# A change to a kernel

A Trainium2 kernel in Tile for eight cores. Each change is traced through the code before it is run; then its result is given, and at the end why.

## The inputs

From the reference program:

~~~python
D_MODEL = 2048
BATCH = 1
SEQ = 256
DEPTH = 1
GRID_W = 64
NA_HEADS = 8
NA_HEAD_DIM = 128
NA_WIDTH = NA_HEADS * NA_HEAD_DIM
NA_MAX_ROWS = 8
NA_COLS = 16
S5_GROUP = 16
S5_GROUPS = 64
S5_WIDTH = S5_GROUP * S5_GROUPS
S5_STATE = 64
D_FF = 256 * (-(-8 * D_MODEL // (3 * 256)))
IN_COLS = 3 * NA_WIDTH + S5_WIDTH + 2 * D_MODEL
LN_EPS = 1e-5
DEEPNORM_ALPHA = (2.0 * DEPTH) ** 0.25
DEEPNORM_BETA = (8.0 * DEPTH) ** -0.25
kernel_name = "hybrid_natten_s5_gated_deepnorm"
_drawn_inputs = setup_float32
def setup_float32(seed: int = 0) -> dict:
    key = jax.random.key(0)
    ks = jax.random.split(key, 32)
    f32 = jnp.float32
    L = DEPTH
    nrm = lambda k, shape, sc: jax.random.normal(k, shape, f32) * sc
    n = jnp.arange(S5_STATE, dtype=f32)
    return {
        "x": nrm(ks[0], (BATCH, SEQ, D_MODEL), 1.0),
        "w_in": nrm(ks[1], (L, D_MODEL, IN_COLS), D_MODEL ** -0.5),
        "b_gate": nrm(ks[2], (L, 2 * D_MODEL), 0.02),
        "na_rpb": nrm(ks[3], (L, NA_HEADS, 2 * NA_MAX_ROWS - 1, 2 * NA_COLS - 1), 0.1),
        "w_na_out": nrm(ks[4], (L, NA_WIDTH, D_MODEL), NA_WIDTH ** -0.5),
        "s5_a_re": -0.5 + nrm(ks[5], (L, 2, S5_GROUPS, S5_STATE), 0.01),
        "s5_a_im": math.pi * n + nrm(ks[6], (L, 2, S5_GROUPS, S5_STATE), 0.01),
        "s5_log_dt": jax.random.uniform(ks[7], (L, 2, S5_GROUPS), f32, math.log(1e-3), math.log(1e-1)),
        "s5_b_re": nrm(ks[8], (L, 2, S5_GROUPS, S5_STATE, S5_GROUP), (2 * S5_GROUP) ** -0.5),
        "s5_b_im": nrm(ks[9], (L, 2, S5_GROUPS, S5_STATE, S5_GROUP), (2 * S5_GROUP) ** -0.5),
        "s5_c_re": nrm(ks[10], (L, 2, S5_GROUPS, S5_GROUP, S5_STATE), (2 * S5_STATE) ** -0.5),
        "s5_c_im": nrm(ks[11], (L, 2, S5_GROUPS, S5_GROUP, S5_STATE), (2 * S5_STATE) ** -0.5),
        "s5_d": nrm(ks[12], (L, S5_GROUPS, S5_GROUP), 1.0),
        "w_glu": nrm(ks[13], (L, S5_WIDTH, S5_WIDTH), S5_WIDTH ** -0.5),
        "b_glu": nrm(ks[14], (L, S5_WIDTH), 0.02),
        "w_s5_out": nrm(ks[15], (L, S5_WIDTH, D_MODEL), S5_WIDTH ** -0.5),
        "w_out": nrm(ks[16], (L, D_MODEL, D_MODEL), DEEPNORM_BETA * D_MODEL ** -0.5),
        "ln1_g": 1.0 + nrm(ks[17], (L, D_MODEL), 0.02),
        "ln1_b": nrm(ks[18], (L, D_MODEL), 0.02),
        "w_ffn_gate": nrm(ks[19], (L, D_MODEL, D_FF), D_MODEL ** -0.5),
        "w_ffn_up": nrm(ks[20], (L, D_MODEL, D_FF), D_MODEL ** -0.5),
        "w_ffn_down": nrm(ks[21], (L, D_FF, D_MODEL), DEEPNORM_BETA * D_FF ** -0.5),
        "ln2_g": 1.0 + nrm(ks[22], (L, D_MODEL), 0.02),
        "ln2_b": nrm(ks[23], (L, D_MODEL), 0.02),
    }
def setup_float32(seed=0):
    import zlib
    import numpy as np
    out = dict(_drawn_inputs(seed))
    spreads = {}
    factors = {'b_gate': 52.792,
     'na_rpb': 8.0,
     's5_a_re': 64.0,
     's5_a_im': 60.592,
     's5_log_dt': 62.0,
     's5_b_re': 64.0,
     's5_b_im': 64.0,
     's5_c_re': 64.0,
     's5_c_im': 64.0,
     'b_glu': 56.612,
     'ln1_g': 2.712,
     'ln1_b': 2.726,
     'ln2_g': 8.015,
     'ln2_b': 8.153}
    for name, (base, spread) in spreads.items():
        noise = np.random.default_rng([zlib.crc32(name.encode()), seed]).standard_normal(out[name].shape)
        drawn = base * np.exp(spread * noise) if base else spread * noise
        out[name] = __import__('jax').numpy.asarray(drawn.astype(out[name].dtype))
    for name, factor in factors.items():
        out[name] = (out[name] * factor).astype(out[name].dtype)
    return out
def setup_inputs():
    return {k: jnp.asarray(v).astype(jnp.bfloat16) for k, v in setup_float32(0).items()}
~~~

## The kernel

This version passes the check below. Parts that the changes do not touch are left out, as marked.

~~~python
import math
import concourse.bass as bass
import concourse.tile as tile
from concourse import mybir
ALL = ("core_a", "core_b", "hbm")
BF = mybir.dt.bfloat16
F32 = mybir.dt.float32
I32 = mybir.dt.int32
AF = mybir.ActivationFunctionType
OP = mybir.AluOpType
ALPHA = 2.0 ** 0.25
EPS = 1e-5
PI = math.pi
MAGIC = 12582912.0
TWO_PI_HI = 6.28125
TWO_PI_LO = 2.0 * math.pi - 6.28125
def input_shard_spec():
    return {
        "na_rpb": (None, ALL, None, None),
        "w_na_out": (None, None, ALL),
        "s5_a_re": (None, None, ALL, None),
        "s5_a_im": (None, None, ALL, None),
# ... lines 23 to 36 left out
def kernel(tc, ins, outs):
    nc = tc.nc
    out = outs[0]
    V, S, G, T, Y = nc.vector, nc.scalar, nc.gpsimd, nc.tensor, nc.sync
# ... lines 41 to 43 left out
    with tc.sbuf_pool(name="base", bufs=1) as pb, tc.psum_pool(name="ps", bufs=8) as pp:
        def bank(shape, dt=F32):
            return pp.tile(shape, dt, name="bk", tag="bk")
        attA = pb.tile([128, 8, 256], BF, name="attA")
        ysA = pb.tile([128, 8, 256], BF, name="ysA")
        ys2A = pb.tile([128, 8, 256], BF, name="ys2A")
        mixA = [pb.tile([128, 8, 256], BF, name=f"mixA{i}") for i in range(2)]
        hA = [pb.tile([128, 8, 258], BF, name=f"hA{i}") for i in range(2)]
        stA = pb.tile([8, 512], F32, name="stA")
        shared = [attA, ysA, ys2A, *mixA, *hA, stA]
        state = {}
        def open_cc(tiles):
            mgr = tc.collective(replica_groups=[list(range(8))], shared_outs=[t[:] for t in tiles], sems=len(tiles))
            cc = mgr.__enter__()
            state.update(mgr=mgr, cc=cc, sems=list(cc.sems))
        def close_cc():
            state["mgr"].__exit__(None, None, None)
        def send(dst_tile, dst, src, pattern, **kw):
            sem = state["sems"].pop(0)
            inc = state["cc"].remote_dma_broadcast_einops(dst, src, remote_sem=sem, repeat=pattern, **kw)
            state["cc"].wait_inc(sem, inc, acquire=[dst_tile[:]])
        def gate(dmas, on):
            for d in dmas:
                tc.add_manual_dep(d.ins, on.ins.name, mybir.DependencyInfo(mybir.DependencyClass.Sync, mybir.DependencyReason.DATA),
                                  reason="weights queue behind the exchange")
        open_cc(shared)
        if True:
            wna = pb.tile([128, 8, 256], BF, name="wna")
            wglu = pb.tile([128, 8, 128], BF, name="wglu")
            wso = pb.tile([128, 8, 256], BF, name="wso")
            wout = pb.tile([128, 16, 256], BF, name="wout")
            wgu = pb.tile([128, 16, 1408], BF, name="wgu")
            ident = pb.tile([128, 128], BF, name="ident")
            rev = pb.tile([128, 128], BF, name="rev")
            ones = pb.tile([128, 128], BF, name="ones")
            onesf = pb.tile([8, 128], F32, name="onesf")
            epst = pb.tile([128, 1], F32, name="epst")
            xown = pb.tile([128, 2, 256], F32, name="xown")
            GA = pb.tile([128, 2, 256], BF, name="GA")
            GS = pb.tile([128, 2, 256], BF, name="GS")
            vt = pb.tile([128, 128], F32, name="vt")
            bgl = pb.tile([128, 5], F32, name="bgl")
# ... lines 86 to 90 left out
            ma = pb.tile([128, 2, 256], BF, name="ma")
            mix = [pb.tile([128, 256], BF, name=f"mix{i}") for i in range(2)]
            with tc.manual_schedule(engines={mybir.EngineType.PE, mybir.EngineType.DVE, mybir.EngineType.Activation, mybir.EngineType.Pool}), tc.sbuf_pool(name="early", bufs=1) as pe:
                wrm = pe.tile([128, 1], F32, name="wrm")
                V.memset(epst[:], EPS)
                S.activation(wrm[:], epst[:], AF.Exp)
                xtok = [pe.tile([128, 2048], BF, name=f"xtok{i}", tag=f"xt{i}") for i in range(2)]
                wu = pe.tile([128, 16, 128], BF, name="wu")
                wq = pe.tile([128, 16, 128], BF, name="wq")
                wk = pe.tile([128, 16, 128], BF, name="wk")
                wv = pe.tile([128, 16, 128], BF, name="wv")
                wga = pe.tile([128, 16, 256], BF, name="wga")
                wgs = pe.tile([128, 16, 256], BF, name="wgs")
                w_in = ins["w_in"]
                def ldw(t, c0, n, k0=0, k1=16):
                    return Y.dma_start(out=t[:, k0:k1], in_=w_in[0, k0 * 128:k1 * 128, bass.ds(pid_sp * n + c0, n)].rearrange("(k p) c -> p k c", p=128))
                arow = pe.tile([128, 128], BF, name="arow")
                V.memset(arow[:], 0.0)
                vrow = pe.tile([128, 128], BF, name="vrow")
                V.memset(vrow[:], 0.0)
                brow = pe.tile([128, 128], BF, name="brow")
                V.memset(brow[:], 0.0)
                wz = pe.tile([128, 512], BF, name="wz")
                V.memset(wz[:], 0.0)
                ldt = pe.tile([128, 8], BF, name="ldt")
                braw = [pe.tile([128, 8, 16], BF, name=f"braw{i}") for i in range(2)]
                crow = [pe.tile([128, 2, 64], BF, name=f"crow{i}") for i in range(2)]
                dcol = pe.tile([128, 1], BF, name="dcol")
                rb = pe.tile([128, 6, 64], BF, name="rb")
# ... lines 120 to 124 left out
                def ldb(E, i, d):
                    E.dma_start(out=braw[i][64 * d:64 * d + 64], in_=ins[("s5_b_re", "s5_b_im")[i]][0, d].rearrange("g s c -> s g c"))
# ... lines 127 to 132 left out
                S.dma_start(out=crow[0][:], in_=ins["s5_c_re"][0].rearrange("d g c s -> (g c) d s"))
                S.dma_start(out=crow[1][:], in_=ins["s5_c_im"][0].rearrange("d g c s -> (g c) d s"))
                ldw(wu, 3072, 128, 0, 8)
                ldw(wu, 3072, 128, 8, 16)
                ldw(wga, 4096, 256, 0, 8)
                ldw(wga, 4096, 256, 8, 16)
                ldw(wq, 0, 128)
                Y.dma_start(out=brow[0:2], in_=ins["b_gate"][0, bass.ds(pid_sp * 256, 256)].rearrange("(k p) -> k p", p=128))
                Y.dma_start(out=brow[2:4], in_=ins["b_gate"][0, bass.ds(pid_sp * 256 + 2048, 256)].rearrange("(k p) -> k p", p=128))
                Y.dma_start(out=brow[4:5], in_=ins["b_glu"][0:1, :])
                rpb = ins["na_rpb"]
                for rr in range(2):
                    base = (5 - rr) * 31 - 48
                    src = bass.AP(rpb[:].tensor, rpb[:].offset + base, [[1, 64], [31, 6], [1, 64]])
                    Y.dma_start(out=rb[64 * rr:64 * rr + 64], in_=src)
                ldw(wk, 1024, 128)
                ldw(wv, 2048, 128)
                Y.dma_start(out=wglu[:], in_=ins["w_glu"][0].rearrange("(k p) c -> p k c", p=128))
                ldw(wgs, 6144, 256, 0, 8)
                ldw(wgs, 6144, 256, 8, 16)
                Y.dma_start(out=wna[:], in_=ins["w_na_out"][0].rearrange("(k p) c -> p k c", p=128))
                Y.dma_start(out=vrow[0:16], in_=ins["ln1_g"][0].rearrange("(k p) -> k p", p=128))
                Y.dma_start(out=vrow[16:32], in_=ins["ln1_b"][0].rearrange("(k p) -> k p", p=128))
                Y.dma_start(out=vrow[32:34], in_=ins["ln1_g"][0, bass.ds(pid_sp * 256, 256)].rearrange("(k p) -> k p", p=128))
                Y.dma_start(out=vrow[34:36], in_=ins["ln1_b"][0, bass.ds(pid_sp * 256, 256)].rearrange("(k p) -> k p", p=128))
                after_ys = [Y.dma_start(out=wso[:], in_=ins["w_s5_out"][0].rearrange("(k p) c -> p k c", p=128)),
                            Y.dma_start(out=wout[:], in_=ins["w_out"][0].rearrange("(k p) c -> p k c", p=128))]
                wg_in, wu_in = ins["w_ffn_gate"][0], ins["w_ffn_up"][0]
                def ldff(w, c0, c1, o, k0=0, k1=16):
                    return Y.dma_start(out=wgu[:, k0:k1, o + c0:o + c1], in_=w[:, c0:c1].rearrange("(k p) c -> p k c", p=128)[:, k0:k1])
# ... lines 163 to 165 left out
                def warm(n, cols=512):
                    w = bank([128, 512])
                    for _ in range(n):
                        T.matmul(w[:, 0:cols], lhsT=wz[:, 0:128], rhs=wz[:, 0:cols], start=True, stop=True)
                exi = pe.tile([128, 59], I32, name="exi")
                ex = pe.tile([128, 59], F32, name="ex")
                lo, hi = slice(0, 64), slice(64, 128)
                G.iota(exi[lo, 0:8], pattern=[[-1, 8]], base=7, channel_multiplier=0)
                G.iota(exi[hi, 0:8], pattern=[[1, 8]], base=0, channel_multiplier=0)
                G.iota(exi[lo, 8:18], pattern=[[1, 10]], base=0, channel_multiplier=0)
                G.iota(exi[hi, 8:18], pattern=[[-1, 10]], base=9, channel_multiplier=0)
                G.iota(exi[lo, 19:27], pattern=[[-1, 8]], base=-1, channel_multiplier=0)
                G.iota(exi[hi, 19:27], pattern=[[1, 8]], base=-8, channel_multiplier=0)
                G.iota(exi[:, 27:59], pattern=[[8, 32]], base=0, channel_multiplier=0)
# ... lines 180 to 182 left out
                nident = pe.tile([128, 128], BF, name="nident")
                G.tensor_scalar(nident[:], ident[:], -1.0, 0.0, OP.mult, OP.add)
                r8m = pe.tile([128, 2, 8, 34], F32, name="r8m")
                G.memset(r8m[:], 0.0)
                Er = pe.tile([128, 2, 8, 34], BF, name="Er")
                Z = pe.tile([128, 2, 8, 34], BF, name="Z")
# ... lines 189 to 194 left out
                am = pe.tile([128, 2, 8], F32, name="am")
                V.tensor_copy(am[:], aps[:, 0:64].rearrange("p (a b) -> p a b", a=2)[:, :, 0:8])
                den = pe.tile([128, 8], F32, name="den")
                d2 = pe.tile([128, 2, 8], F32, name="d2")
                inv = pe.tile([128, 2, 8], F32, name="inv")
                G.tensor_tensor(d2[:], am[:], am[:], OP.mult)
                G.tensor_tensor(den[:], d2[:, 0], d2[:, 1], OP.add)
                bx = pe.tile([128, 2, 8, 16, 8], BF, name="bx", tag="bx")
                G.tensor_copy(bx[:, 0], braw[0][:].unsqueeze(3).to_broadcast([128, 8, 16, 8]))
                G.tensor_copy(bx[:, 1], braw[1][:].unsqueeze(3).to_broadcast([128, 8, 16, 8]))
                dt = pe.tile([128, 8], F32, name="dt")
                S.activation(dt[:], ldt[:], AF.Exp)
                lt = pe.tile([128, 2, 8], F32, name="lt")
                V.tensor_tensor(lt[:, 0], am[:, 0], dt[:], OP.mult)
                V.scalar_tensor_tensor(lt[:, 1], am[:, 1], 1.0 / (2 * PI), dt[:], OP.mult, OP.mult)
                mag = pe.tile([128, 8, 19], F32, name="mag")
# ... lines 211 to 213 left out
                r8 = pe.tile([128, 8], F32, name="r8")
                S.activation(r8[:], lt[:, 0], AF.Exp, scale=8.0)
                SC = 2 * PI * (1 - 1e-6)
                def turns(n, e0, name):
                    a = pe.tile([128, 8, n], F32, name="a" + name)
                    r = pe.tile([128, 8, n], F32, name="r" + name)
                    V.tensor_tensor(a[:], lt[:, 1].unsqueeze(2).to_broadcast([128, 8, n]),
                                    ex[:, e0:e0 + n].unsqueeze(1).to_broadcast([128, 8, n]), OP.mult)
                    V.tensor_scalar(r[:], a[:], MAGIC, -MAGIC, OP.add, OP.add)
                    V.tensor_tensor(a[:], a[:], r[:], OP.subtract)
                    return a, r
                aA, rA = turns(19, 8, "A")
                aB, rB = turns(32, 27, "B")
                xT = pe.tile([128, 16, 256], BF, name="xT")
                def xtr(tt, kh, ev):
                    xps = bank([128, 8, 128], BF)
                    for k in range(8):
                        T.transpose(xps[:, k], xtok[tt][:, kh * 1024 + k * 128:kh * 1024 + (k + 1) * 128], ident[:])
                    ev(xT[:, kh * 8:kh * 8 + 8, tt * 128:(tt + 1) * 128], xps[:])
                snA = pe.tile([128, 8, 19], F32, name="snA")
                rc = pe.tile([128, 8, 32], BF, name="rc")
                rs = pe.tile([128, 2, 8, 32], BF, name="rs")
                lp = pe.tile([128, 2, 8, 8], BF, name="lp")
                lam = pe.tile([128, 2, 8, 11], F32, name="lam")
                pr = [pe.tile([128, 2, 8, 128], BF, name=f"pr{i}") for i in range(2)]
                def prod(i, j, E=V):
                    E.tensor_tensor(pr[i][:, j].rearrange("p g (c t) -> p g c t", t=8), bx[:, j],
                                    lp[:, i].unsqueeze(2).to_broadcast([128, 8, 16, 8]), OP.mult)
# ... lines 242 to 250 left out
                prod(0, 0)
                xtr(1, 0, S.copy)
                prod(1, 1)
                xtr(1, 1, S.copy)
                prod(1, 0)
                V.reciprocal(den[:], den[:])
# ... lines 257 to 261 left out
                cst = pe.tile([128, 2, 8, 16], BF, name="cst")
                for i in range(2):
                    cps = bank([128, 128], BF)
                    T.transpose(cps[:], crow[i][:].rearrange("p d s -> p (d s)"), ident[:])
                    S.activation(cst[:, i], cps[:].rearrange("p (g c) -> p g c", g=8), AF.Copy, scale=1.0 if i == 0 else -1.0)
                cx = [pe.tile([128, 8, 16, 10], BF, name=f"cx{i}", tag=f"xt{i}") for i in range(2)]
                S.activation(rB[:], aB[:], AF.Sin, scale=0.5 * SC)
                G.tensor_copy(cx[1][:], cst[:, 1].unsqueeze(3).to_broadcast([128, 8, 16, 10]))
                G.tensor_copy(cx[0][:], cst[:, 0].unsqueeze(3).to_broadcast([128, 8, 16, 10]))
                fq = pe.tile([128, 2, 2, 8], F32, name="fq")
                F = pe.tile([128, 2, 8], F32, name="F")
# ... lines 273 to 276 left out
                lm = pe.tile([128, 2, 2, 8, 10], F32, name="lm")
                lc = pe.tile([128, 3, 8, 10], BF, name="lc")
                for i in range(2):
                    V.tensor_tensor(lm[:, i], lam[:, :, :, 0:10], F[:, i].unsqueeze(1).unsqueeze(3).to_broadcast([128, 2, 8, 10]), OP.mult)
                def proj(w, cols=slice(0, 128)):
                    ps = bank([128, 256])
                    for k in range(16):
                        T.matmul(ps[:], lhsT=w[:, k, cols], rhs=xT[:, k], start=(k == 0), stop=(k == 15))
                    return ps
                def proj_half(ps, w, cols, h):
                    for k in range(8 * h, 8 * h + 8):
                        T.matmul(ps[:], lhsT=w[:, k, cols], rhs=xT[:, k], start=(k == 0), stop=(k == 15))
                def gtanh(gps, dst, bcol, ft):
                    S.activation(dst[:, ft], gps[:], AF.Tanh, bias=bgl[:, bcol + ft:bcol + ft + 1], scale=0.5)
                def gproj(w, dst, bcol, ft):
                    gtanh(proj(w, slice(ft * 128, ft * 128 + 128)), dst, bcol, ft)
                Pt = pe.tile([128, 2, 8, 128], BF, name="Pt")
                terms = (((0, 0, ident), (1, 1, nident)), ((1, 0, ident), (0, 1, ident)))
                def ptr(o, gh):
                    pps = bank([128, 4, 128])
                    for g4 in range(4):
                        for n, (i, j, idn) in enumerate(terms[o]):
                            T.matmul(pps[:, g4], lhsT=pr[i][:, j, gh * 4 + g4], rhs=idn[:], start=(n == 0), stop=(n == 1))
                    S.copy(Pt[:, o, gh * 4:gh * 4 + 4], pps[:])
                ups = proj(wu)
                uT = pe.tile([128, 256], BF, name="uT")
                S.copy(uT[:], ups[:])
                ptr(0, 0)
                S.activation(rs[:, 0], aB[:], AF.Sin, scale=SC)
                ptr(0, 1)
                ptr(1, 0)
                ptr(1, 1)
                S.activation(rB[:], rB[:], AF.Square)
                S.activation(rs[:, 1], aB[:], AF.Sin, scale=-SC)
                V.tensor_tensor(lc[:, 0], lm[:, 0, 0], lm[:, 1, 1], OP.subtract)
                V.tensor_tensor(lc[:, 1], lm[:, 0, 1], lm[:, 1, 0], OP.add)
                V.scalar_tensor_tensor(lc[:, 2], lm[:, 0, 1], -1.0, lm[:, 1, 0], OP.mult, OP.subtract)
                Vt = pe.tile([128, 2, 16, 8], BF, name="Vt")
                V.transpose(Vt[:].rearrange("p g c t -> p t (g c)"), uT[:].rearrange("p (j t) -> p t j", t=8))
                V.tensor_scalar(rc[:], rB[:], -2.0, 1.0, OP.mult, OP.add)
                def lcx(i):
                    return lc[:, i].unsqueeze(2).to_broadcast([128, 8, 16, 10])
                ct = [pe.tile([128, 8, 16, 10], BF, name=f"ct{i}", tag=("ct0", "ct1", "ct0", "bx")[i]) for i in range(4)]
                CL = [pe.tile([128, 8, 16, 10], BF, name=f"CL{i}") for i in range(2)]
# ... lines 321 to 325 left out
                bz = [[pe.tile([128, 8, 32], BF, name=f"bz{d}{i}") for i in range(2)] for d in range(2)]
# ... lines 327 to 337 left out
                qT = pe.tile([128, 256], BF, name="qT")
                kT = pe.tile([128, 256], BF, name="kT")
                vv = pe.tile([128, 2, 128], BF, name="vv")
                u2 = bank([128, 2, 4, 32], BF)
                for a in range(2):
                    T.transpose(u2[:, a].rearrange("p q k -> p (q k)"), Vt[:, a].rearrange("p c t -> p (c t)"), ident[:])
                aps_g = [bank([128, 256]) for _ in range(2)]
                proj_half(aps_g[0], wga, slice(0, 128), 0)
                U = pe.tile([128, 8, 32], BF, name="U")
                Ur = pe.tile([128, 8, 32], BF, name="Ur")
                S.copy(U[:].rearrange("p (q a) k -> p a q k", a=2), u2[:])
                S.copy(Ur[:].rearrange("p (q a) k -> p a q k", a=2)[:, :, :, ::-1], u2[:])
                Eps = bank([128, 2, 8, 32])
                for d, src in ((0, U), (1, Ur)):
                    h = (lo, hi)[d]
                    for i in range(2):
                        for g in range(8):
                            T.matmul(Eps[h, i, g], lhsT=Pt[:, i, g, h], rhs=src[:, g], start=True, stop=True)
                Eb = pe.tile([128, 2, 8, 32], BF, name="Eb")
                S.copy(Eb[:], Eps[:])
                proj_half(aps_g[1], wga, slice(128, 256), 0)
                proj_half(aps_g[0], wga, slice(0, 128), 1)
                proj_half(aps_g[1], wga, slice(128, 256), 1)
                bps = bank([128, 128], BF)
                T.transpose(bps[:], brow[:], ident[:])
                S.mul(bgl[:], bps[:, 0:5], 0.5)
                S.activation(wrm[:], epst[:], AF.Gelu_apprx_tanh)
                for ft in range(2):
                    gtanh(aps_g[ft], GA, 0, ft)
                qps = proj(wq)
                S.mul(qT[:], qps[:], 128.0 ** -0.5)
                for rr in range(2):
                    h = slice(64 * rr, 64 * rr + 64)
                    G.affine_select(rb[h, :, 0:48], rb[h, :, 0:48], pattern=[[0, 6], [1, 48]], compare_op=OP.is_ge,
                                    fill=-1e30, base=-55, channel_multiplier=1)
                    G.affine_select(rb[h, :, 16:64], rb[h, :, 16:64], pattern=[[0, 6], [-1, 48]], compare_op=OP.is_ge,
                                    fill=-1e30, base=70 - 16, channel_multiplier=-1)
                G.memset(rev[:], 0.0)
                for rr in range(2):
                    h = slice(64 * rr, 64 * rr + 64)
                    G.affine_select(rev[h, h], rev[h, h], pattern=[[1, 64]], compare_op=OP.not_equal,
                                    fill=1.0, base=-63, channel_multiplier=1)
                dmask = pe.tile([128, 32], BF, name="dmask")
                G.memset(dmask[:], 0.0)
                for q in range(4):
                    G.affine_select(dmask[:], dmask[:], pattern=[[-1, 32]], compare_op=OP.not_equal, fill=1.0, base=-32 * q, channel_multiplier=1)
                dcf = pe.tile([128, 1], F32, name="dcf")
                G.tensor_copy(dcf[:], dcol[:])
                sps0 = bank([128, 2, 15, 16])
                for q in range(4):
                    o = slice(32 * q, 32 * q + 32)
                    for a in range(2):
                        g = 2 * q + a
                        for (d, pos, w, e0, st, en) in ((0, 7, 8, 0, True, False), (1, 7, 1, 9, False, True), (1, 0, 7, 2, True, True)):
                            for i in range(2):
                                T.matmul(sps0[o, a, pos:pos + w], lhsT=bz[d][i][:, g], rhs=CL[i][:, g, :, e0:e0 + w].rearrange("p c t -> p t c"),
                                         start=(st and i == 0), stop=(en and i == 1))
                strip = pe.tile([128, 2, 15, 16], BF, name="strip")
                S.copy(strip[:], sps0[:])
                kps = proj(wk)
                S.copy(kT[:], kps[:])
                sps = bank([128, 2, 256])
                for qt in range(2):
                    T.matmul(sps[:, qt], lhsT=qT[:, qt * 128:(qt + 1) * 128], rhs=kT[:], start=True, stop=False)
                    e0 = (2, 0)[qt]
                    T.matmul(sps[:, qt], lhsT=rev[:], rhs=rb[:, e0:e0 + 4].rearrange("p e k -> p (e k)"), start=False, stop=True)
                m1 = pe.tile([128, 2, 8, 32], BF, name="m1", tag="m1")
                m2 = pe.tile([128, 2, 8, 32], BF, name="m2", tag="m2")
                rcb = rc[:].unsqueeze(1).to_broadcast([128, 2, 8, 32])
                V.tensor_tensor(m1[:], Eb[:], rcb, OP.mult)
                V.tensor_tensor(m2[:, 0], Eb[:, 1], rs[:, 0], OP.mult)
                V.tensor_tensor(m2[:, 1], Eb[:, 0], rs[:, 1], OP.mult)
                V.tensor_tensor(Er[:, :, :, 0:32], m1[:], m2[:], OP.add)
                fl = "p a b c -> p (a b c)"
                V.tensor_tensor_scan(Z[:].rearrange(fl)[:, 1:544], r8m[:].rearrange(fl)[:, 0:543], Er[:].rearrange(fl)[:, 0:543], 0.0, OP.mult, OP.add)
                mx = pe.tile([128, 2], F32, name="mx")
                n1 = pe.tile([128, 2, 8, 32], BF, name="n1", tag="m1")
                n2 = pe.tile([128, 2, 8, 32], BF, name="n2", tag="m2")
                SS = pe.tile([128, 2, 8, 32], BF, name="SS")
                V.tensor_tensor(n1[:], Z[:, :, :, 0:32], rcb, OP.mult)
                V.tensor_tensor(n2[:, 0], Z[:, 1, :, 0:32], rs[:, 1], OP.mult)
                V.tensor_tensor(n2[:, 1], Z[:, 0, :, 0:32], rs[:, 0], OP.mult)
                V.tensor_tensor(SS[lo], n1[lo], n2[lo], OP.add)
                V.tensor_tensor(SS[hi][:, :, :, ::-1], n1[hi], n2[hi], OP.add)
                V.scalar_tensor_tensor(strip[:, :, 7], dmask[:].rearrange("p (a c) -> p a c", a=2), dcf[:], sps0[:, :, 7], OP.mult, OP.add)
                yps = bank([128, 2, 128])
                for t in range(8):
                    for q in range(4):
                        o = slice(32 * q, 32 * q + 32)
                        T.matmul(yps[o], lhsT=uT[o, t::8], rhs=strip[o, :, 7 - t:15 - t].rearrange("p a t c -> p a (t c)"),
                                 start=(t == 0), stop=False)
                for i in range(2):
                    for q in range(4):
                        for a in range(2):
                            g = 2 * q + a
                            T.matmul(yps[32 * q:32 * q + 32, a], lhsT=SS[:, i, g], rhs=CL[i][:, g, :, 1:9].rearrange("p c t -> p t c"),
                                     start=False, stop=(i == 1 and a == 1))
                vps = bank([128, 128], BF)
                T.transpose(vps[:], vrow[:], ident[:])
                V.tensor_reduce(mx[:], sps[:], axis=mybir.AxisListType.X, op=OP.max, negate=True)
                Yg = pe.tile([128, 8, 32], BF, name="Yg")
                S.activation(Yg[:].rearrange("p t (a c) -> p a t c", a=2), yps[:].rearrange("p a (t c) -> p a t c", t=8), AF.Gelu_apprx_tanh)
                Yt = pe.tile([128, 32, 8], BF, name="Yt")
                ytr = V.transpose(Yt[:].rearrange("p j t -> p t j"), Yg[:].rearrange("p t c -> p (t c)"))
                send(ysA, ysA[:], Yt[:].rearrange("p j t -> p (j t)"), "R p f -> S p R f")
                gate(after_ys, ytr)
                pex = pe.tile([128, 2, 256], BF, name="pex")
                sm = pe.tile([128, 2], F32, name="sm")
                for qt in range(2):
                    S.activation(pex[:, qt], sps[:, qt], AF.Exp, bias=mx[:, qt:qt + 1], accum_out=sm[:, qt:qt + 1])
                V.reciprocal(sm[:], sm[:])
                dg = pe.tile([128, 2, 128], BF, name="dg")
                for qt in range(2):
                    G.tensor_scalar(dg[:, qt], ident[:], sm[:, qt:qt + 1], 0.0, OP.mult, OP.add)
                for tt in range(2):
                    vps2 = bank([128, 128])
                    for k in range(16):
                        T.matmul(vps2[:], lhsT=xT[:, k, tt * 128:(tt + 1) * 128], rhs=wv[:, k], start=(k == 0), stop=(k == 15))
                    S.copy(vv[:, tt], vps2[:])
                S.copy(vt[:], vps[:])
                ptp = bank([128, 2, 256])
                for kt in range(2):
                    for qt in range(2):
                        T.matmul(ptp[:, kt, qt * 128:(qt + 1) * 128], lhsT=pex[:, qt, kt * 128:(kt + 1) * 128], rhs=dg[:, qt], start=True, stop=True)
                pT = pe.tile([128, 2, 256], BF, name="pT")
                S.copy(pT[:], ptp[:])
                aps2 = bank([128, 256])
                for kt in range(2):
                    T.matmul(aps2[:], lhsT=vv[:, kt], rhs=pT[:, kt], start=(kt == 0), stop=(kt == 1))
                atT = pe.tile([128, 256], BF, name="atT")
                V.tensor_copy(atT[:], aps2[:])
                send(attA, attA[:], atT[:], "R p f -> S p R f")
                zps = bank([128, 256])
                for k in range(8):
                    T.matmul(zps[:], lhsT=wglu[:, k], rhs=ysA[:, k], start=(k == 0), stop=(k == 7))
                zt = pe.tile([128, 256], BF, name="zt")
                S.activation(zt[:], zps[:], AF.Tanh, bias=bgl[:, 4:5], scale=0.5)
                ys2 = pe.tile([128, 256], BF, name="ys2")
                ys2i = V.scalar_tensor_tensor(ys2[:], zt[:], 1.0, ysA[:, bass.ds(pid_v, 1)].rearrange("p a f -> p (a f)"), OP.add, OP.mult)
                send(ys2A, ys2A[:], ys2[:], "R p f -> S p R f")
                gate(after_ys2, ys2i)
                for ft in range(2):
                    G.tensor_copy(hA[ft][:, :, 256:258], vt[:, ft:32:2].rearrange("p (v k) -> p k v", v=2))
                V.tensor_scalar(xown[:], xT[:, bass.ds(pid_v * 2, 2), :], ALPHA, None, OP.mult)
                def naout(ft):
                    ps = bank([128, 256])
                    for k in range(8):
                        T.matmul(ps[:], lhsT=wna[:, k, ft * 128:(ft + 1) * 128], rhs=attA[:, k], start=(k == 0), stop=(k == 7))
                    V.scalar_tensor_tensor(ma[:, ft], GA[:, ft], 1.0, ps[:], OP.add, OP.mult)
                gproj(wgs, GS, 2, 0)
                gproj(wgs, GS, 2, 1)
                naout(0)
                mt = pe.tile([128, 2, 256], BF, name="mt", tag="ct0")
                sops = [bank([128, 256]) for _ in range(2)]
                def s5out(ft):
                    for k in range(8):
                        T.matmul(sops[ft][:], lhsT=wso[:, k, ft * 128:(ft + 1) * 128], rhs=ys2A[:, k], start=(k == 0), stop=(k == 7))
                def mixf(ft):
                    V.scalar_tensor_tensor(mt[:, ft], GS[:, ft], 1.0, sops[ft][:], OP.add, OP.mult)
                    mi = V.scalar_tensor_tensor(mix[ft][:], mt[:, ft], 0.5, ma[:, ft], OP.mult, OP.add)
                    send(mixA[ft], mixA[ft][:], mix[ft][:], "R p f -> S p R f")
                    return mi
                s5out(0)
                mixf(0)
                naout(1)
                s5out(1)
                mi = mixf(1)
            with tc.manual_schedule(engines={mybir.EngineType.PE}), tc.sbuf_pool(name="late", bufs=1, reuse_waits="tile") as pl:
                wz2 = pl.tile([128, 512], BF, name="wz2")
                G.memset(wz2[:], 0.0)
                def warm(n):
                    w = bank([128, 512])
                    for _ in range(n):
                        T.matmul(w[:], lhsT=wz2[:, 0:128], rhs=wz2[:], start=True, stop=True)
                after_act = []
                wdn = [pl.tile([128, 8, 256], BF, name=f"wdn{i}") for i in range(5)]
                wdh = pl.tile([128, 8, 256], BF, name="wdh")
                wdv = ins["w_ffn_down"][0].rearrange("(r j) c -> j r c", r=8)
                after_h.append(Y.dma_start(out=wdh[64:128], in_=wdv[0:64]))
                for i in range(5):
                    (after_h if i < 3 else after_act).append(Y.dma_start(out=wdn[i][:], in_=wdv[64 + i * 128:192 + i * 128]))
                g2 = pl.tile([128, 256], BF, name="g2")
                b2 = pl.tile([128, 256], BF, name="b2")
# ... lines 521 to 523 left out
                h32 = pl.tile([128, 2, 256], F32, name="h32")
                hb = pl.tile([128, 2, 2, 256], BF, name="hb")
                hg = [pl.tile([128, 256], BF, name=f"hg{i}") for i in range(2)]
# ... lines 527 to 542 left out
                strow = pl.tile([1, 512], F32, name="strow")
# ... lines 544 to 546 left out
                actA = [pl.tile([128, 8, 256], BF, name=f"actA{i}") for i in range(5)]
                actH = pl.tile([128, 8, 256], BF, name="actH")
                fsA = [pl.tile([128, 8, 2], F32, name=f"fsA{i}") for i in range(2)]
                finA = [pl.tile([128, 8, 256], BF, name=f"finA{i}") for i in range(2)]
                close_cc()
                open_cc([*actA, actH, *fsA, *finA])
                def tile_lhs(j, r, ph):
                    return wgu[:, 2 * r + ph, j * 128:(j + 1) * 128]
                def mm_half(ps, j, ph):
                    for r in range(8):
                        T.matmul(ps[:], lhsT=tile_lhs(j, r, ph), rhs=hA[ph][:, r], start=(ph == 0 and r == 0), stop=(ph == 1 and r == 7))
                sgt = pl.tile([128, 6, 256], BF, name="sgt")
                def affine(ps):
                    a = pl.tile([128, 256], F32, name="af", tag="af", bufs=3)
                    wg = pl.tile([128, 2], F32, name="wg", tag="wg", bufs=3)
                    V.tensor_copy(wg[:], ps[:, 256:258])
                    V.tensor_tensor(a[:], ps[:, 0:256], rstd[:], OP.mult)
                    V.scalar_tensor_tensor(a[:], nmr[:], wg[:, 0:1], a[:], OP.mult, OP.add)
                    return a, wg
                def silu(a, wg, j):
                    S.activation(sgt[64:128, j], a[0:64], AF.Silu, bias=wg[0:64, 1:2])
                    if j < 5:
                        S.activation(sgt[0:64, j + 1], a[64:128], AF.Silu, bias=wg[64:128, 1:2])
                def up_act(a, wg, slot, p0, p1, dst):
                    return V.scalar_tensor_tensor(dst, a[p0:p1], wg[p0:p1, 1:2], sgt[p0:p1, slot], OP.add, OP.mult)
# ... lines 572 to 577 left out
                nmu = pl.tile([128, 256], F32, name="nmu")
                var = pl.tile([128, 256], F32, name="var")
                msq = pl.tile([128, 256], F32, name="msq")
                rstd = pl.tile([128, 256], F32, name="rstd")
                nmr = pl.tile([128, 256], F32, name="nmr")
# ... lines 583 to 592 left out
                for j in range(2, 11):
# ... lines 594 to 599 left out
                    elif j == 5:
                        silu(a, wg, 5)
                        ah = pl.tile([128, 256], BF, name="ah")
# ... lines 603 to 605 left out
                    else:
                        i = j - 6
                        aa = pl.tile([128, 256], BF, name="aa", tag="aa", bufs=5)
# ... lines 609 to 612 left out
                sqw = pl.tile([128, 1], F32, name="sqw")
                S.activation(sqw[:], sgt[:, 5, 0:1], AF.Sqrt, scale=0.0)
                ha = pl.tile([128, 2, 256], BF, name="ha")
                ht = pl.tile([128, 2, 256], F32, name="ht")
# ... lines 617 to 622 left out
                def down(n, tt, start, stop):
                    gath, w = pend[n]
                    for r in range(8):
                        T.matmul(dps[tt][:], lhsT=gath[:, r, tt * 128:(tt + 1) * 128], rhs=w[:, r],
                                 start=(start and r == 0), stop=(stop and r == 7))
# ... lines 628 to 638 left out
                for tt in range(2):
                    fs = pl.tile([128, 2], F32, name=f"fst{tt}")
                    f = pl.tile([128, 256], F32, name=f"ff{tt}")
                    sq = pl.tile([128, 256], BF, name="sq", tag="sq", bufs=2)
# ... lines 643 to 648 left out
                for tt in range(2):
                    f = ff[tt]
                    tot = pl.tile([128, 2], F32, name=f"tot{tt}")
                    V.tensor_reduce(tot[:], fsA[tt][:].rearrange("p r s -> p s r"), axis=mybir.AxisListType.X, op=OP.add)
                    mu2 = pl.tile([128, 1], F32, name=f"mu2{tt}")
                    v2 = pl.tile([128, 1], F32, name=f"v2{tt}")
# ... lines 655 to 660 left out
                    fin = pl.tile([128, 256], BF, name=f"fin{tt}")
# ... lines 662 to 668 left out
~~~

## The check

Each version is built for the chip and then run in the instruction-level simulator with its race detector on. The run must end, and the outputs must be finite and agree with the reference within bounds. A version can fail by a data race, a semaphore race, a deadlock, NaN or inf, wrong values, a read of memory that it has not written, or a refusal by the build. The simulator fills memory that was never written with NaN and refuses most reads of bytes that still belong to an earlier tile. Tile gives a tile its slot at its first write; tiles of one tag take their slots in the order in which the code first writes them, while other ready work may be reordered; a deadlock over slots is found when the kernel is built.

## Change 1, to the kernel above

~~~diff
--- before.py
+++ after.py
@@ -150,12 +150,12 @@
                 Y.dma_start(out=wglu[:], in_=ins["w_glu"][0].rearrange("(k p) c -> p k c", p=128))
                 ldw(wgs, 6144, 256, 0, 8)
                 ldw(wgs, 6144, 256, 8, 16)
-                Y.dma_start(out=wna[:], in_=ins["w_na_out"][0].rearrange("(k p) c -> p k c", p=128))
                 Y.dma_start(out=vrow[0:16], in_=ins["ln1_g"][0].rearrange("(k p) -> k p", p=128))
                 Y.dma_start(out=vrow[16:32], in_=ins["ln1_b"][0].rearrange("(k p) -> k p", p=128))
                 Y.dma_start(out=vrow[32:34], in_=ins["ln1_g"][0, bass.ds(pid_sp * 256, 256)].rearrange("(k p) -> k p", p=128))
                 Y.dma_start(out=vrow[34:36], in_=ins["ln1_b"][0, bass.ds(pid_sp * 256, 256)].rearrange("(k p) -> k p", p=128))
-                after_ys = [Y.dma_start(out=wso[:], in_=ins["w_s5_out"][0].rearrange("(k p) c -> p k c", p=128)),
+                after_ys = [Y.dma_start(out=wna[:], in_=ins["w_na_out"][0].rearrange("(k p) c -> p k c", p=128)),
+                            Y.dma_start(out=wso[:], in_=ins["w_s5_out"][0].rearrange("(k p) c -> p k c", p=128)),
                             Y.dma_start(out=wout[:], in_=ins["w_out"][0].rearrange("(k p) c -> p k c", p=128))]
                 wg_in, wu_in = ins["w_ffn_gate"][0], ins["w_ffn_up"][0]
                 def ldff(w, c0, c1, o, k0=0, k1=16):
@@ -266,6 +266,9 @@
                     S.activation(cst[:, i], cps[:].rearrange("p (g c) -> p g c", g=8), AF.Copy, scale=1.0 if i == 0 else -1.0)
                 cx = [pe.tile([128, 8, 16, 10], BF, name=f"cx{i}", tag=f"xt{i}") for i in range(2)]
                 S.activation(rB[:], aB[:], AF.Sin, scale=0.5 * SC)
+                S.activation(rB[:], rB[:], AF.Square)
+                S.activation(rs[:, 0], aB[:], AF.Sin, scale=SC)
+                S.activation(rs[:, 1], aB[:], AF.Sin, scale=-SC)
                 G.tensor_copy(cx[1][:], cst[:, 1].unsqueeze(3).to_broadcast([128, 8, 16, 10]))
                 G.tensor_copy(cx[0][:], cst[:, 0].unsqueeze(3).to_broadcast([128, 8, 16, 10]))
                 fq = pe.tile([128, 2, 2, 8], F32, name="fq")
@@ -302,12 +305,9 @@
                 uT = pe.tile([128, 256], BF, name="uT")
                 S.copy(uT[:], ups[:])
                 ptr(0, 0)
-                S.activation(rs[:, 0], aB[:], AF.Sin, scale=SC)
                 ptr(0, 1)
                 ptr(1, 0)
                 ptr(1, 1)
-                S.activation(rB[:], rB[:], AF.Square)
-                S.activation(rs[:, 1], aB[:], AF.Sin, scale=-SC)
                 V.tensor_tensor(lc[:, 0], lm[:, 0, 0], lm[:, 1, 1], OP.subtract)
                 V.tensor_tensor(lc[:, 1], lm[:, 0, 1], lm[:, 1, 0], OP.add)
                 V.scalar_tensor_tensor(lc[:, 2], lm[:, 0, 1], -1.0, lm[:, 1, 0], OP.mult, OP.subtract)
@@ -355,17 +355,19 @@
                             T.matmul(Eps[h, i, g], lhsT=Pt[:, i, g, h], rhs=src[:, g], start=True, stop=True)
                 Eb = pe.tile([128, 2, 8, 32], BF, name="Eb")
                 S.copy(Eb[:], Eps[:])
-                proj_half(aps_g[1], wga, slice(128, 256), 0)
-                proj_half(aps_g[0], wga, slice(0, 128), 1)
-                proj_half(aps_g[1], wga, slice(128, 256), 1)
+                S.activation(wrm[:], epst[:], AF.Gelu_apprx_tanh)
                 bps = bank([128, 128], BF)
                 T.transpose(bps[:], brow[:], ident[:])
                 S.mul(bgl[:], bps[:, 0:5], 0.5)
-                S.activation(wrm[:], epst[:], AF.Gelu_apprx_tanh)
-                for ft in range(2):
-                    gtanh(aps_g[ft], GA, 0, ft)
-                qps = proj(wq)
-                S.mul(qT[:], qps[:], 128.0 ** -0.5)
+                proj_half(aps_g[1], wga, slice(128, 256), 0)
+                proj_half(aps_g[0], wga, slice(0, 128), 1)
+                gtanh(aps_g[0], GA, 0, 0)
+                dmask = pe.tile([128, 32], BF, name="dmask")
+                G.memset(dmask[:], 0.0)
+                for q in range(4):
+                    G.affine_select(dmask[:], dmask[:], pattern=[[-1, 32]], compare_op=OP.not_equal, fill=1.0, base=-32 * q, channel_multiplier=1)
+                dcf = pe.tile([128, 1], F32, name="dcf")
+                G.tensor_copy(dcf[:], dcol[:])
                 for rr in range(2):
                     h = slice(64 * rr, 64 * rr + 64)
                     G.affine_select(rb[h, :, 0:48], rb[h, :, 0:48], pattern=[[0, 6], [1, 48]], compare_op=OP.is_ge,
@@ -377,12 +379,6 @@
                     h = slice(64 * rr, 64 * rr + 64)
                     G.affine_select(rev[h, h], rev[h, h], pattern=[[1, 64]], compare_op=OP.not_equal,
                                     fill=1.0, base=-63, channel_multiplier=1)
-                dmask = pe.tile([128, 32], BF, name="dmask")
-                G.memset(dmask[:], 0.0)
-                for q in range(4):
-                    G.affine_select(dmask[:], dmask[:], pattern=[[-1, 32]], compare_op=OP.not_equal, fill=1.0, base=-32 * q, channel_multiplier=1)
-                dcf = pe.tile([128, 1], F32, name="dcf")
-                G.tensor_copy(dcf[:], dcol[:])
                 sps0 = bank([128, 2, 15, 16])
                 for q in range(4):
                     o = slice(32 * q, 32 * q + 32)
@@ -394,13 +390,8 @@
                                          start=(st and i == 0), stop=(en and i == 1))
                 strip = pe.tile([128, 2, 15, 16], BF, name="strip")
                 S.copy(strip[:], sps0[:])
-                kps = proj(wk)
-                S.copy(kT[:], kps[:])
-                sps = bank([128, 2, 256])
-                for qt in range(2):
-                    T.matmul(sps[:, qt], lhsT=qT[:, qt * 128:(qt + 1) * 128], rhs=kT[:], start=True, stop=False)
-                    e0 = (2, 0)[qt]
-                    T.matmul(sps[:, qt], lhsT=rev[:], rhs=rb[:, e0:e0 + 4].rearrange("p e k -> p (e k)"), start=False, stop=True)
+                qps = proj(wq)
+                S.mul(qT[:], qps[:], 128.0 ** -0.5)
                 m1 = pe.tile([128, 2, 8, 32], BF, name="m1", tag="m1")
                 m2 = pe.tile([128, 2, 8, 32], BF, name="m2", tag="m2")
                 rcb = rc[:].unsqueeze(1).to_broadcast([128, 2, 8, 32])
@@ -432,15 +423,22 @@
                             g = 2 * q + a
                             T.matmul(yps[32 * q:32 * q + 32, a], lhsT=SS[:, i, g], rhs=CL[i][:, g, :, 1:9].rearrange("p c t -> p t c"),
                                      start=False, stop=(i == 1 and a == 1))
-                vps = bank([128, 128], BF)
-                T.transpose(vps[:], vrow[:], ident[:])
-                V.tensor_reduce(mx[:], sps[:], axis=mybir.AxisListType.X, op=OP.max, negate=True)
                 Yg = pe.tile([128, 8, 32], BF, name="Yg")
                 S.activation(Yg[:].rearrange("p t (a c) -> p a t c", a=2), yps[:].rearrange("p a (t c) -> p a t c", t=8), AF.Gelu_apprx_tanh)
                 Yt = pe.tile([128, 32, 8], BF, name="Yt")
                 ytr = V.transpose(Yt[:].rearrange("p j t -> p t j"), Yg[:].rearrange("p t c -> p (t c)"))
                 send(ysA, ysA[:], Yt[:].rearrange("p j t -> p (j t)"), "R p f -> S p R f")
                 gate(after_ys, ytr)
+                proj_half(aps_g[1], wga, slice(128, 256), 1)
+                gtanh(aps_g[1], GA, 0, 1)
+                kps = proj(wk)
+                S.copy(kT[:], kps[:])
+                sps = bank([128, 2, 256])
+                for qt in range(2):
+                    T.matmul(sps[:, qt], lhsT=qT[:, qt * 128:(qt + 1) * 128], rhs=kT[:], start=True, stop=False)
+                    e0 = (2, 0)[qt]
+                    T.matmul(sps[:, qt], lhsT=rev[:], rhs=rb[:, e0:e0 + 4].rearrange("p e k -> p (e k)"), start=False, stop=True)
+                V.tensor_reduce(mx[:], sps[:], axis=mybir.AxisListType.X, op=OP.max, negate=True)
                 pex = pe.tile([128, 2, 256], BF, name="pex")
                 sm = pe.tile([128, 2], F32, name="sm")
                 for qt in range(2):
@@ -454,19 +452,6 @@
                     for k in range(16):
                         T.matmul(vps2[:], lhsT=xT[:, k, tt * 128:(tt + 1) * 128], rhs=wv[:, k], start=(k == 0), stop=(k == 15))
                     S.copy(vv[:, tt], vps2[:])
-                S.copy(vt[:], vps[:])
-                ptp = bank([128, 2, 256])
-                for kt in range(2):
-                    for qt in range(2):
-                        T.matmul(ptp[:, kt, qt * 128:(qt + 1) * 128], lhsT=pex[:, qt, kt * 128:(kt + 1) * 128], rhs=dg[:, qt], start=True, stop=True)
-                pT = pe.tile([128, 2, 256], BF, name="pT")
-                S.copy(pT[:], ptp[:])
-                aps2 = bank([128, 256])
-                for kt in range(2):
-                    T.matmul(aps2[:], lhsT=vv[:, kt], rhs=pT[:, kt], start=(kt == 0), stop=(kt == 1))
-                atT = pe.tile([128, 256], BF, name="atT")
-                V.tensor_copy(atT[:], aps2[:])
-                send(attA, attA[:], atT[:], "R p f -> S p R f")
                 zps = bank([128, 256])
                 for k in range(8):
                     T.matmul(zps[:], lhsT=wglu[:, k], rhs=ysA[:, k], start=(k == 0), stop=(k == 7))
@@ -478,15 +463,32 @@
                 gate(after_ys2, ys2i)
                 for ft in range(2):
                     G.tensor_copy(hA[ft][:, :, 256:258], vt[:, ft:32:2].rearrange("p (v k) -> p k v", v=2))
+                ptp = bank([128, 2, 256])
+                for kt in range(2):
+                    for qt in range(2):
+                        T.matmul(ptp[:, kt, qt * 128:(qt + 1) * 128], lhsT=pex[:, qt, kt * 128:(kt + 1) * 128], rhs=dg[:, qt], start=True, stop=True)
+                pT = pe.tile([128, 2, 256], BF, name="pT")
+                S.copy(pT[:], ptp[:])
+                gs0 = bank([128, 256])
+                proj_half(gs0, wgs, slice(0, 128), 0)
+                aps2 = bank([128, 256])
+                for kt in range(2):
+                    T.matmul(aps2[:], lhsT=vv[:, kt], rhs=pT[:, kt], start=(kt == 0), stop=(kt == 1))
+                atT = pe.tile([128, 256], BF, name="atT")
+                V.tensor_copy(atT[:], aps2[:])
+                send(attA, attA[:], atT[:], "R p f -> S p R f")
+                proj_half(gs0, wgs, slice(0, 128), 1)
+                gtanh(gs0, GS, 2, 0)
+                gproj(wgs, GS, 2, 1)
+                vps = bank([128, 128], BF)
+                T.transpose(vps[:], vrow[:], ident[:])
+                S.copy(vt[:], vps[:])
                 V.tensor_scalar(xown[:], xT[:, bass.ds(pid_v * 2, 2), :], ALPHA, None, OP.mult)
                 def naout(ft):
                     ps = bank([128, 256])
                     for k in range(8):
                         T.matmul(ps[:], lhsT=wna[:, k, ft * 128:(ft + 1) * 128], rhs=attA[:, k], start=(k == 0), stop=(k == 7))
                     V.scalar_tensor_tensor(ma[:, ft], GA[:, ft], 1.0, ps[:], OP.add, OP.mult)
-                gproj(wgs, GS, 2, 0)
-                gproj(wgs, GS, 2, 1)
-                naout(0)
                 mt = pe.tile([128, 2, 256], BF, name="mt", tag="ct0")
                 sops = [bank([128, 256]) for _ in range(2)]
                 def s5out(ft):
@@ -498,9 +500,10 @@
                     send(mixA[ft], mixA[ft][:], mix[ft][:], "R p f -> S p R f")
                     return mi
                 s5out(0)
+                naout(0)
                 mixf(0)
+                s5out(1)
                 naout(1)
-                s5out(1)
                 mi = mixf(1)
             with tc.manual_schedule(engines={mybir.EngineType.PE}), tc.sbuf_pool(name="late", bufs=1, reuse_waits="tile") as pl:
                 wz2 = pl.tile([128, 512], BF, name="wz2")
~~~

### Trace

1. The diff, hunk by hunk.
 - a. The `wna` load moves behind the four `vrow` loads and into `after_ys`.
 - b. The `rB` Square and the two `rs` Sins move up to just after the half-angle Sin, and their old places are removed.
 - c. After `Eb`: the Gelu table warm-up on `wrm` comes first, then the `bps` transpose and `bgl`. Next come `aps_g[1]` half 0, `aps_g[0]` half 1 and one `gtanh`. The `dmask`/`dcf` block moves up.
 - d. `proj(wq)` now follows `strip`. `proj(wk)`, `sps` and the `mx` reduce move behind the `ysA` send, joined by `aps_g[1]` half 1 and its `gtanh`.
 - e. The `vps` transpose and `S.copy(vt[:], vps[:])` leave their places. `ptp`, `pT`, `aps2`, `atT` and the `attA` send move behind the `ys2A` send.
 - f. A new bank `gs0` replaces the first `gproj(wgs, GS, 2, 0)`, split around the `aps2` matmuls. After `gproj(wgs, GS, 2, 1)` come `vps` and the `vt` copy.
 - g. The tail order becomes `s5out(0)`, `naout(0)`, `mixf(0)`, `s5out(1)`, `naout(1)`, `mixf(1)`.

2. Hunk a. Is `wna` still loaded before its first read, and can the gate form a cycle? `gate(after_ys, ytr)` makes each DMA in the list wait for the `Yt` transpose. The first reader is `naout(0)`, on PE after `s5out(0)`. `ytr` needs `Yg`, which needs `yps`, which needs `uT`, `strip`, `SS` and `CL`; nothing printed on that path reads `wna`. The `wglu`, `wgs` and `vrow` loads are issued before the gated ones on the same queue, so they are not held behind them. No cycle; the read of `wna` is ordered by Tile's tracking of the tile.

3. Hunk b. `rB` is written by `S.activation(rB[:], aB[:], AF.Sin, scale=0.5 * SC)` and squared in place right after. The printed reader is `V.tensor_scalar(rc[:], rB[:], -2.0, 1.0, ...)`, later, and it wants the square. `rs[:, 0]` and `rs[:, 1]` read `aB`, which `turns` has produced. The readers of `rs` are the `m2` and `n2` products, far later. Lines 273 to 276 are left out; `rc` and `rs` reach their readers with the same values as far as the printed lines show.

4. Hunk c. `gtanh(aps_g[0], GA, 0, 0)` reads `bgl[:, 0:1]`. `S.mul(bgl[:], bps[:, 0:5], 0.5)` stands three calls earlier on ScalarE. The accumulation group of `aps_g[0]` has k 0 to 7 before `U`, k 8 to 15 here, `start` at k = 0 and `stop` at k = 15. Its bank is its own, so the groups between cannot clear its bits; the PSUM page of the Trainium skill confines such a clear to the bank that the output touches. `aps_g[1]` runs k 0 to 7 here and 8 to 15 after the `ysA` send: the same condition, a separate bank. `dmask` and `dcf` are written before `V.scalar_tensor_tensor(strip[:, :, 7], dmask..., dcf[:], ...)`. Fine.

5. Banks under the one tag, `bufs=8`, in first-write order from `u2`: u2 0, g0 1, g1 2, Eps 3, bps 4, sps0 5, qps 6, yps 7, kps 0, sps 1, vps2 2 and 3, zps 4, ptp 5, gs0 6, aps2 7, second GS bank 0, vps 1, sops[0] 2, naout 3, sops[1] 4, naout 5. (The numbering is relative; a free pool is at least as permissive.)
 - kps on 0 needs the `U`/`Ur` copies of `u2` done; they come earlier.
 - sps on 1 needs the first `gtanh`, earlier.
 - The first vps2 on 2 needs `gtanh(aps_g[1], GA, 0, 1)`, which stands before `kps`.
 - ptp on 5 needs the last reads of `sps0`, the strip copy and the VectorE line, both before `yps`.
 - gs0 on 6 needs `S.mul(qT...)`; aps2 on 7 needs the `Yg` activation; vps on 1 needs both `pex` activations and the `mx` reduce, all earlier.
 No matmul waits for a release that stands behind it, so no slot deadlock follows.

6. Hunk d. `sps` reads `qT` (written after `strip`), `kT`, `rev` and `rb`; all writers stand earlier. `mx` is reduced after `sps` and before `pex` uses it as `bias=mx[:, qt:qt + 1]`. ScalarE order: `Yg` Gelu, `GA` Tanh, `kT` copy, `pex` Exp, `vv` copies, `zt` Tanh. Nothing reads ahead of its writer here.

7. Hunk e, attention tail. `ptp` reads `pex` and `dg`; `dg` is on GpSimd from SBUF `ident` and `sm`, unmoved. `aps2` reads `vv` and `pT`, both written. The `attA` send follows `atT`. Semaphores: `send` does `state["sems"].pop(0)`, so the order is now ysA, ys2A, attA, mixA0, mixA1. Each broadcast and its `wait_inc` take the same `sem`, the same program runs on all eight cores, and each `pop(0)` removes one semaphore from the list, so no two of these `send` calls take the same semaphore.

8. Hunk e, `vt`. Which lines read it, and who writes it before? After the change the text reads, in this order:
 - `gate(after_ys2, ys2i)`
 - `G.tensor_copy(hA[ft][:, :, 256:258], vt[:, ft:32:2].rearrange("p (v k) -> p k v", v=2))` for ft 0 and 1
 - `ptp`, `pT`, `gs0`, `aps2`, the `attA` send, the two GS projections
 - `T.transpose(vps[:], vrow[:], ident[:])` and `S.copy(vt[:], vps[:])`.
 In the old text `S.copy(vt[:], vps[:])` stood before `ptp`, ahead of the GpSimd loop. The loop is a context line of the diff and did not move; the writer moved past it.

9. Could the tracked dependencies still put the copy first? Tile records dependencies as instructions are traced: the loop is traced as a read of `vt`, and the later `S.copy` becomes a write after that read, so the copy must wait for the GpSimd reads. The block is also a `manual_schedule` that includes Activation and Pool, but it keeps the written order only within each engine, so it is the tracked dependency that orders the copy after the GpSimd reads. So the reads come first on every schedule.

10. Has `vt` any other writer? It is `pb.tile([128, 128], F32, name="vt")` in a pool of `bufs=1`; the only printed write is the moved `S.copy`. Lines 86 to 90, 120 to 132 and 242 to 261 are left out; none of the printed lines suggests an earlier fill, and a fill there would have been redundant with the full `S.copy`. For ft = 0 the read takes columns 0, 2, ..., 30, sixteen fp32 values in each of 128 partitions; for ft = 1 columns 1, 3, ..., 31. These would be ln1_g and ln1_b. None has been written at that moment. A tile gets its slot at its first write, so the read refers to a tile that nothing has written yet.

11. What would follow if the read went through: NaN lands in `hA[ft][:, :, 256:258]`, which `mm_half` feeds as `rhs=hA[ph][:, r]`. Then `wg` takes `ps[:, 256:258]` and spreads it through the gate and up terms. The read of unwritten memory precedes any such spread.

12. Hunks f and g. `gs0` has k 0 to 7, then `aps2` in another bank, then k 8 to 15, and `gtanh(gs0, GS, 2, 0)` reads `bgl` column 2. `mixf(0)` needs `GS[:, 0]`, `sops[0]` and `ma[:, 0]`, all issued earlier; `mixf(1)` likewise with index 1. `mt` shares tag `ct0` with finished `ct` tiles. These hold.

13. Weighing. The only fault found is the GpSimd loop reading `vt` ahead of its sole printed writer, certain on every schedule. The expected first failure is a read of memory never written. A NaN report, or a refusal at build because the tile has no slot, are the nearer alternatives for how it is named; races and deadlock have no support in the steps above.

Verdict before the run: it reads memory that it has not written, or goes out of bounds (chance of passing: 3 in 100).

### Result

The version read memory that it had not written, or went out of bounds.

~~~text
concourse.bass_interp.WorkerFailure: Worker process crashed during simulation: 1 (exit code 1), 2 (exit code 1), 3 (exit code 1), 4 (exit code 1), 5 (exit code 1), 6 (exit code 1), 7 (exit code 1), 8 (exit code 1)
Worker 1 raised RuntimeError: Attempt to read data for sbuf tensor vt_130 (id: 27) accessed memory that's uninitialized
(The other workers' errors are in this exception's `raised`, and on stderr.)
~~~

## Trying a fix

Steps 8 to 10 found this fault. The message's `vt_130` (id 27), named by Worker 1, is `vt`: the GpSimd loop filling `hA[ft][:, :, 256:258]` reads it before `S.copy(vt[:], vps[:])`. The reader should follow that copy, leaving the late `vps` transpose as the change wants it.

~~~diff
--- before.py
+++ after.py
@@ -462,6 +462,4 @@
                 send(ys2A, ys2A[:], ys2[:], "R p f -> S p R f")
                 gate(after_ys2, ys2i)
-                for ft in range(2):
-                    G.tensor_copy(hA[ft][:, :, 256:258], vt[:, ft:32:2].rearrange("p (v k) -> p k v", v=2))
                 ptp = bank([128, 2, 256])
                 for kt in range(2):
@@ -484,4 +482,6 @@
                 T.transpose(vps[:], vrow[:], ident[:])
                 S.copy(vt[:], vps[:])
+                for ft in range(2):
+                    G.tensor_copy(hA[ft][:, :, 256:258], vt[:, ft:32:2].rearrange("p (v k) -> p k v", v=2))
                 V.tensor_scalar(xown[:], xT[:, bass.ds(pid_v * 2, 2), :], ALPHA, None, OP.mult)
                 def naout(ft):
~~~

With the loop behind the copy, Tile records a read after a write, and GpSimd waits for all of `vt`. The loop still precedes `mm_half`, the printed reader of `hA`. No tile, bank or semaphore is added, so slot order and space totals stay. The remaining risk is a fault that the early stop hid, in the moved `attA` exchange or in a left-out line that reads `rB` or `rs`; nothing printed supports one. Chance of passing: 90 in 100.

The patched version passed the check.

The run confirms that the program reads nothing unwritten once the loop follows the `vt` copy, and that the rest of the change meets the check; the patched version was not run on a chip. The patch cures the fault and adds only the order the values need. It gives up the loop's early place. Moving the `vps` transpose and `vt` copy ahead of the loop would also put the writer first, but it would undo that part of the change, and it was not run.

## Why change 1 failed

Tile records dependencies in the order in which the code is traced, so in straight code, without a manual dependency such as `gate` adds, a read can wait only for a writer that stands before it. Before the change the `vt` copy stood ahead of `ptp`, and so ahead of the loop, which protected these lines. A chip would be harmed too: the loop would copy stale SBUF bytes in place of ln1_g and ln1_b into the two extra columns used by `mm_half`. This was not run.

The trace in hindsight. The forecast was right, by the right cause. Steps 8 to 10 decided it. Two steps are false in part. The sequence of step 5 puts g1 before Eps and bps, but in the changed text `aps_g[1]` is first written by `proj_half(aps_g[1], wga, slice(128, 256), 0)`, which stands behind the `bps` transpose. By first write Eps takes 2, bps 3 and g1 4. In that numbering the first vps2 therefore waits for the `Eb` copy, the second for `S.mul(bgl[:], bps[:, 0:5], 0.5)`, and it is zps, on 4, that needs `gtanh(aps_g[1], GA, 0, 1)`. All three stand earlier in the code, so the conclusion that no slot deadlock follows still holds. Step 10 counts lines 125, 126 and 251 to 256 among those left out; they are printed, and none of them writes `vt`, so its conclusion is not touched. Step 3 and step 10 rested partly on left-out lines; the message settles the doubt of step 10, as no unseen line had filled `vt` by then. The pass of the patched version fits what the trace concludes on banks, semaphores and `wna`.

To carry over. When a change moves the writer of a tile to a later place, search all lines that now stand ahead of that place, the unmoved context lines included, for every read that needs its values, on any engine.
